# A change to a kernel

A Trainium2 kernel in Tile. Each change is traced through the code before it is run; then its result is given, and at the end why.

## The reference

~~~python
import math
import jax, jax.numpy as jnp
from jax import lax
import numpy as np
D_MODEL = 1024
BATCH = 1
SEQ = 1024
DEPTH = 1
PLE_DIM = 256
MIX_WIDTH = D_MODEL
ATTN_WIDTH = MIX_WIDTH // 2
SGU_WIDTH = MIX_WIDTH - ATTN_WIDTH
HEAD_DIM = 64
N_ATTN_HEADS = ATTN_WIDTH // HEAD_DIM
N_SGU_GROUPS = 4
SGU_GROUP_DIM = SGU_WIDTH // N_SGU_GROUPS
SGU_CHUNK = 128
DILATION_PAIRS = ((128, 1), (512, 4), (2048, 16))
QBLK = 128
D_FF = ((8 * D_MODEL + 3 * 256 - 1) // (3 * 256)) * 256
PROJ_COLS = 3 * ATTN_WIDTH + 2 * SGU_WIDTH
EPS = 1e-6
NEG = -1e30
kernel_name = "hybrid_dilated_attn_gmlp_block"
def rmsnorm(x, g):
    xf = x.astype(jnp.float32)
    y = xf * lax.rsqrt(jnp.mean(xf * xf, axis=-1, keepdims=True) + EPS)
    return (y * g.astype(jnp.float32)).astype(x.dtype)
def layernorm(x, g, b):
    xf = x.astype(jnp.float32)
    mu = jnp.mean(xf, axis=-1, keepdims=True)
    xc = xf - mu
    y = xc * lax.rsqrt(jnp.mean(xc * xc, axis=-1, keepdims=True) + EPS)
    return (y * g.astype(jnp.float32) + b.astype(jnp.float32)).astype(x.dtype)
def dilated_branch(q, k, v, slopes, window, dilation):
    B, H, S, hd = q.shape
    span = dilation * QBLK
    s_pad = -(-S // span) * span
    M = s_pad // dilation
    nb = M // QBLK
    n_steps = window // dilation
    pad = ((0, 0), (0, 0), (0, s_pad - S), (0, 0))
    def to_blocks(t):
        t = jnp.pad(t, pad).reshape(B, H, M, dilation, hd).transpose(0, 1, 3, 2, 4)
        return t.reshape(B, H, dilation, nb, QBLK, hd)
    def with_prev(t):
        prev = jnp.pad(t, ((0, 0), (0, 0), (0, 0), (1, 0), (0, 0), (0, 0)))[:, :, :, :-1]
        return jnp.concatenate([prev, t], axis=-2)
    qb = to_blocks(q)
    kc = with_prev(to_blocks(k))
    vc = with_prev(to_blocks(v))
    s = jnp.einsum('bhrnqc,bhrnkc->bhrnqk', qb, kc)
    qi = jnp.arange(QBLK)[:, None]
    ki = jnp.arange(2 * QBLK)[None, :]
    steps = QBLK + qi - ki
    blk = jnp.arange(nb)[:, None, None]
    valid = (steps >= 0) & (steps <= n_steps) & (blk * QBLK - QBLK + ki >= 0)
    dist = (jnp.clip(steps, 0, None) * dilation).astype(jnp.float32)
    bias = -slopes[:, None, None] * dist[None]
    s = s + bias[None, :, None, None]
    s = jnp.where(valid[None, None, None], s, NEG)
    mx = jnp.max(s, axis=-1, keepdims=True)
    e = jnp.exp(s - mx)
    den = jnp.sum(e, axis=-1)
    o = jnp.einsum('bhrnqk,bhrnkc->bhrnqc', e, vc) / den[..., None]
    lse = mx[..., 0] + jnp.log(den)
    o = o.reshape(B, H, dilation, M, hd).transpose(0, 1, 3, 2, 4).reshape(B, H, s_pad, hd)[:, :, :S]
    lse = lse.reshape(B, H, dilation, M).transpose(0, 1, 3, 2).reshape(B, H, s_pad)[:, :, :S]
    return o, lse
def dilated_attention(q, k, v):
    B, S, _ = q.shape
    dtype = q.dtype
    def heads(t):
        return t.reshape(B, S, N_ATTN_HEADS, HEAD_DIM).transpose(0, 2, 1, 3).astype(jnp.float32)
    qh = heads(q) * (HEAD_DIM ** -0.5)
    kh, vh = heads(k), heads(v)
    slopes = 2.0 ** (-8.0 * (jnp.arange(N_ATTN_HEADS, dtype=jnp.float32) + 1.0) / N_ATTN_HEADS)
    outs, lses = [], []
    for window, dilation in DILATION_PAIRS:
        o, l = dilated_branch(qh, kh, vh, slopes, window, dilation)
        outs.append(o)
        lses.append(l)
    w = jax.nn.softmax(jnp.stack(lses, axis=0), axis=0)
    out = jnp.sum(w[..., None] * jnp.stack(outs, axis=0), axis=0)
    return out.transpose(0, 2, 1, 3).reshape(B, S, ATTN_WIDTH).astype(dtype)
def spatial_gating(u, z, ln_g, ln_b, w_s, b_s):
    B, S, _ = u.shape
    nc = S // SGU_CHUNK
    u = jax.nn.gelu(u).reshape(B, S, N_SGU_GROUPS, SGU_GROUP_DIM)
    z = jax.nn.gelu(z).reshape(B, S, N_SGU_GROUPS, SGU_GROUP_DIM)
    z = layernorm(z, ln_g, ln_b)
    zc = z.reshape(B, nc, SGU_CHUNK, N_SGU_GROUPS, SGU_GROUP_DIM)
    causal = jnp.tril(jnp.ones((SGU_CHUNK, SGU_CHUNK), dtype=w_s.dtype))
    wm = w_s * causal[None]
    mixed = jnp.einsum('gij,bnjgc->bnigc', wm, zc) + b_s.T[None, None, :, :, None]
    out = u * mixed.reshape(B, S, N_SGU_GROUPS, SGU_GROUP_DIM)
    return out.reshape(B, S, SGU_WIDTH)
def setup_inputs(seed: int = 0) -> dict:
    key = jax.random.key(seed)
    ks = jax.random.split(key, 20)
    f32 = jnp.float32
    def nrm(k, shape, scale):
        return jax.random.normal(k, shape, f32) * scale
    def gain(k, shape):
        return 1.0 + 0.05 * jax.random.normal(k, shape, f32)
    L = DEPTH
    return {
        "x": jax.random.normal(ks[0], (BATCH, SEQ, D_MODEL), f32),
        "p": jax.random.normal(ks[1], (DEPTH, BATCH, SEQ, PLE_DIM), f32),
        "ln_pre_mix": gain(ks[2], (L, D_MODEL)),
        "w_in": nrm(ks[3], (L, D_MODEL, PROJ_COLS), D_MODEL ** -0.5),
        "sgu_ln_g": gain(ks[4], (L, SGU_GROUP_DIM)),
        "sgu_ln_b": nrm(ks[5], (L, SGU_GROUP_DIM), 0.02),
        "w_spatial": nrm(ks[6], (L, N_SGU_GROUPS, SGU_CHUNK, SGU_CHUNK), SGU_CHUNK ** -0.5),
        "b_spatial": gain(ks[7], (L, N_SGU_GROUPS, SGU_CHUNK)),
        "attn_out_norm": gain(ks[8], (L, ATTN_WIDTH)),
        "sgu_out_norm": gain(ks[9], (L, SGU_WIDTH)),
        "w_out": nrm(ks[10], (L, MIX_WIDTH, D_MODEL), MIX_WIDTH ** -0.5),
        "ln_post_mix": gain(ks[11], (L, D_MODEL)),
        "ln_pre_ffn": gain(ks[12], (L, D_MODEL)),
        "w_gate_up": nrm(ks[13], (L, D_MODEL, 2 * D_FF), D_MODEL ** -0.5),
        "w_down": nrm(ks[14], (L, D_FF, D_MODEL), D_FF ** -0.5),
        "ln_post_ffn": gain(ks[15], (L, D_MODEL)),
        "w_pe_gate": nrm(ks[16], (L, D_MODEL, D_MODEL), D_MODEL ** -0.5),
        "b_pe_gate": nrm(ks[17], (L, D_MODEL), 0.02),
        "w_pe_proj": nrm(ks[18], (L, PLE_DIM, D_MODEL), PLE_DIM ** -0.5),
    }
def reference(x, p, ln_pre_mix, w_in, sgu_ln_g, sgu_ln_b, w_spatial, b_spatial,
              attn_out_norm, sgu_out_norm, w_out, ln_post_mix, ln_pre_ffn, w_gate_up,
              w_down, ln_post_ffn, w_pe_gate, b_pe_gate, w_pe_proj):
    h = x
    splits = [ATTN_WIDTH, 2 * ATTN_WIDTH, 3 * ATTN_WIDTH, 3 * ATTN_WIDTH + SGU_WIDTH]
    for i in range(DEPTH):
        a = rmsnorm(h, ln_pre_mix[i])
        proj = a @ w_in[i]
        q, k, v, u, z = jnp.split(proj, splits, axis=-1)
        attn = dilated_attention(q, k, v)
        sgu = spatial_gating(u, z, sgu_ln_g[i], sgu_ln_b[i], w_spatial[i], b_spatial[i])
        groups = jnp.concatenate([rmsnorm(attn, attn_out_norm[i]),
                                  rmsnorm(sgu, sgu_out_norm[i])], axis=-1)
        mixed = groups @ w_out[i]
        h = h + rmsnorm(mixed, ln_post_mix[i])
        f = rmsnorm(h, ln_pre_ffn[i])
        g, up = jnp.split(f @ w_gate_up[i], 2, axis=-1)
        y = (jax.nn.silu(g) * up) @ w_down[i]
        h = h + rmsnorm(y, ln_post_ffn[i])
        gate = jax.nn.sigmoid(h @ w_pe_gate[i] + b_pe_gate[i])
        h = h + gate * (p[i] @ w_pe_proj[i])
    return h
_drawn_inputs = setup_inputs
def setup_inputs(seed=0):
    import zlib
    import numpy as np
    out = dict(_drawn_inputs(seed))
    spreads = {}
    factors = {'sgu_ln_g': 15.116, 'sgu_ln_b': 30.38, 'b_pe_gate': 29.152, 'b_spatial': 4.555}
    for name, (base, spread) in spreads.items():
        noise = np.random.default_rng([zlib.crc32(name.encode()), seed]).standard_normal(out[name].shape)
        drawn = base * np.exp(spread * noise) if base else spread * noise
        out[name] = __import__('jax').numpy.asarray(drawn.astype(out[name].dtype))
    for name, factor in factors.items():
        out[name] = (out[name] * factor).astype(out[name].dtype)
    return out
~~~

## The kernel

This version passes the check below. Parts that the changes do not touch are left out, as marked.

~~~python
import bisect
import heapq
from contextlib import ExitStack
import numpy as np
import concourse.bass as bass
import concourse.tile as tile
from concourse import mybir
from concourse._compat import with_exitstack
F32 = mybir.dt.float32
F32R = mybir.dt.float32r
AF = mybir.ActivationFunctionType
ALU = mybir.AluOpType
PSUM = bass.MemoryType.PSUM
P = 128
S = 1024
D = 1024
NT = S // P
KT = D // P
H = 8
HD = 64
AW = 512
FF = 2816
NN = FF // P
NG = NN // 2
PLE = 256
EPS = 1e-6
NEG = -1e30
DILATIONS = ((128, 1), (512, 4), (2048, 16))
LO, HI = slice(0, 512), slice(512, 1024)
ADD, SUB, MUL = ALU.add, ALU.subtract, ALU.mult
class Buf:
    def __init__(self, kind, shape, dt, name, group):
        self.kind, self.shape, self.dt, self.name, self.group = kind, shape, dt, name, group
        n = int(np.prod(shape[1:]))
        self.unit = n if kind == "P" else max(1, n // 64)
        self.idx = np.arange(n).reshape(shape[1:])
        self.seen, self.real, self.left, self.born, self.last, self.slot = [], None, 0, None, None, None
        self.until, self.ahead = 0.0, 0
class Ref:
    def __init__(self, buf, path, idx, parts, dt):
        self.buf, self.path, self.idx, self.parts, self.dt = buf, path, idx, parts, dt
    def __getitem__(self, key):
        key = key if isinstance(key, tuple) else (key,)
        a, b, _ = key[0].indices(self.parts[1] - self.parts[0])
        parts = (self.parts[0] + a, self.parts[0] + b)
        return Ref(self.buf, self.path + (lambda v: v[key],), self.idx[key[1:]], parts, self.dt)
    def then(self, f, idx=None, dt=None):
        return Ref(self.buf, self.path + (f,), self.idx if idx is None else idx, self.parts, dt or self.dt)
    def f32(self):
        return self.then(lambda v: v.bitcast(F32), dt=F32)
    def split(self, n):
        idx = self.idx.reshape(-1, n)
        return self.then(lambda v: v.rearrange("p (k n) -> p k n", n=n), idx)
    def flat(self):
        return self.then(lambda v: v.rearrange("p a b -> p (a b)"), self.idx.reshape(-1))
    def over(self, k):
        return self.then(lambda v: v.unsqueeze(1).to_broadcast([P, k, v.shape[-1]]))
    def along(self, n):
        return self.then(lambda v: v.unsqueeze(2).to_broadcast([P, v.shape[-1], n]))
    def ap(self):
        v = self.buf.real
        for f in self.path:
            v = f(v)
        return v
    def mask(self):
        m = 0
        for i in np.unique(self.idx // self.buf.unit):
            m |= 1 << int(i)
        q = 0
        for i in range(self.parts[0] // 32, (self.parts[1] + 31) // 32):
            q |= 1 << i
        return m, q
    @property
    def psum(self):
        return self.buf.kind == "P"
    @property
    def n(self):
        return self.idx.size
# ... lines 79 to 81 left out
LATENCY = {"tensor": 0.06, "vector": 0.04, "scalar": 0.04, "gpsimd": 0.09, "sync": 0.12}
TABLES = {AF.Exp: 1, AF.Gelu_apprx_tanh: 2, AF.Silu: 3, AF.Sigmoid: 4}
class Graph:
    CAP = {"M": 47, "S": 14, "T": 28, "P": 8}
    BYTES = {"M": 4096, "S": 2048, "T": 32}
    MARGIN = 0.25
    WINDOW = 400
    LOOK = {"tensor": 80, "vector": 40, "scalar": 40, "gpsimd": 20, "sync": 12}
    def __init__(self):
        self.ops, self.all, self.uid, self.limits, self.rank = [], [], 0, {}, 0
    def buf(self, kind, shape, dt=F32, group=None):
        self.uid += 1
        b = Buf(kind, list(shape), dt, f"{kind.lower()}_{self.uid}", group)
        return Ref(b, (), b.idx, (0, shape[0]), dt)
    def call(self, engine, what, *args, after=(), **kw):
        o = Op()
        o.i, o.what, o.args, o.kw = len(self.ops), what, args, kw
        o.engines = (engine,) if isinstance(engine, str) else engine
        refs = [v for v in args if isinstance(v, Ref)]
        outs = [kw[k] for k in ("out", "accum_out") if isinstance(kw.get(k), Ref)]
        if "out" not in kw and refs and isinstance(args[0], Ref):
            outs.insert(0, refs.pop(0))
        ins = refs + [v for k, v in kw.items() if isinstance(v, Ref) and k not in ("out", "accum_out")]
        return self.add(o, outs, ins, after)
    def add(self, o, outs, ins, after):
        deps = {id(x): x for x in after}
        o.new = []
# ... lines 109 to 135 left out
    def price(self, o, outs, ins):
        o.cost, o.port, o.table, o.bytes, o.sure = {}, {}, None, 0, 0.0
        n = max([v.n for v in outs[:1] + ins[:1]])
        for e in o.engines:
# ... lines 140 to 178 left out
            o.cost[e], o.port[e] = (busy, done), port
    def order(self):
        ops = self.ops
        n = len(ops)
        for o in ops:
            o.waits = len(o.deps)
            for d in o.deps:
                d.users.append(o)
# ... lines 187 to 195 left out
        group = {}
        engines = ("tensor", "vector", "scalar", "gpsimd", "sync")
        at = dict.fromkeys(engines, 0.0)
# ... lines 199 to 248 left out
        for o in ops:
            o.start = None
            if not o.waits:
                release(o)
        left = n
        while left:
# ... lines 255 to 264 left out
            for e in engines:
                if at[e] > now + 1e-9 or not waiting[e]:
                    continue
                o = pick(e, now)
# ... lines 269 to 307 left out
                for u in o.users:
                    u.waits -= 1
                    if not u.waits:
                        release(u)
                heapq.heappush(events, at[e])
                heapq.heappush(events, now + 0.02)
        return sorted(ops, key=lambda o: (o.start, o.i))
    def issue(self, tc, ctx):
        nc = tc.nc
        pools = {}
        for k in self.CAP:
            space = {"space": PSUM} if k == "P" else {}
            pools[k] = ctx.enter_context(tc.tile_pool(name=f"pool_{k.lower()}", bufs=1, **space))
        fixed = ctx.enter_context(tc.tile_pool(name="fixed", bufs=1))
        for b in self.all:
            if b.kind == "C":
                b.real = fixed.tile(b.shape, b.dt, name=b.name)
            elif b.kind == "D":
                b.real = tc.dram_tile(b.shape, b.dt, name=b.name)
        for o in self.order():
            for b in o.new:
                b.real = pools[b.kind].tile(b.shape, b.dt, tag=f"{b.kind.lower()}{b.slot}", name=b.name)
            real = lambda v: v.ap() if isinstance(v, Ref) else v
            getattr(getattr(nc, o.engine), o.what)(
                *[real(v) for v in o.args], **{k: real(v) for k, v in o.kw.items()}
            )
@with_exitstack
def hybrid_block(ctx: ExitStack, tc, a, out):
    G = Graph()
    def M(dt=F32, shape=(P, 1024), group=None):
        return G.buf("M", shape, dt, group)
    def SM(dt=F32, shape=(P, 512), group=None):
        return G.buf("S", shape, dt, group)
    def PB(shape=(P, 512), group=None):
        return G.buf("P", shape, F32, group)
    def T1(n=1):
        return G.buf("T", (P, 8))[:, :n]
    def C(shape):
        return G.buf("C", shape)
    def DR(shape):
        return G.buf("D", shape)
    def pe(what, *args, **kw):
        return G.call("tensor", what, *args, **kw)
    def dve(what, **kw):
        return G.call("vector", what, **kw)
    def load(dst, src, rate=1.0):
        o = G.call("sync", "dma_start", dst, src)
        o.bytes /= rate
        return o
    def tt(dst, x, y, op=ADD, engines="vector"):
        return G.call(engines, "tensor_tensor", out=dst, in0=x, in1=y, op=op)
    def copy(dst, src):
        return G.call("scalar", "copy", dst, src)
    def act(dst, src, f, **kw):
        return G.call("scalar", "activation", dst, src, f, **kw)
    def split(hi, lo, x, engines="vector"):
        copy(hi, x)
        tt(lo, x, hi.f32(), SUB, engines)
    EITHER = ("vector", "gpsimd")
    AFTER = {}
    w_in, w_out, w_gu, w_dn = (a[n][0] for n in ("w_in", "w_out", "w_gate_up", "w_down"))
    w_pg, w_pp = a["w_pe_gate"][0], a["w_pe_proj"][0]
    def rows(w, k0, nk, c0, ncol):
        return w[k0 * P : (k0 + nk) * P, c0 : c0 + ncol].rearrange("(k p) n -> p k n", p=P)
    def piece_a(w, c0, kk):
        return (512, [rows(w, 4 * kk + 2 * i, 2, c0, 512) for i in range(2)])
    def piece_2(w, c0, c1):
        return (256, [[rows(w, 4 * i, 4, c, P) for c in (c0, c1)] for i in range(2)])
    def piece_r(w, k0):
        return (1024, [rows(w, k0 + i, 1, 0, 1024) for i in range(2)])
    def load_raw(piece, group="raw"):
        n, parts = piece
        raws = []
# ... lines 381 to 389 left out
        return raws
    def split_raw(raws, n, engines="vector", gains=None):
        got = []
        for raw in raws:
# ... lines 394 to 404 left out
    def weights(piece, gains=None):
        return split_raw(load_raw(piece), piece[0], "vector", gains)
    ident, mhalf = C([P, P]), C([P, 8])
    G.call("vector", "memset", mhalf, -0.5)
    def bcast(dst, src):
        load(dst, src.partition_broadcast(P), 0.55)
    def rstd_from(ssq, n, count):
        r, r2 = T1(n), T1(n)
        G.call("gpsimd", "tensor_scalar", out=r, in0=ssq, scalar1=1.0 / count, scalar2=EPS, op0=MUL, op1=ADD)
        tt(r2, r, mhalf[:, :n], ALU.pow, "gpsimd")
        return r2
    def sumsq(x, junk):
        acc = T1()
        act(junk, x, AF.Square, accum_out=acc)
        return acc
    def norm_apply(dst, x, rstd, g):
        dve("scalar_tensor_tensor", out=dst, in0=x, scalar=rstd, in1=g, op0=MUL, op1=MUL)
    def transposed(src, n, group=None):
        ps = PB((P, n, P), group)
        for j in range(n):
            pe("transpose", ps[:, j, :], src[:, j * P : (j + 1) * P], ident)
        return ps
    def mm3(ps, l, r, first, last, **kw):
        pe("matmul", ps, l[0], r[0], start=first, stop=False, **kw)
        pe("matmul", ps, l[0], r[1], start=False, stop=False, **kw)
        pe("matmul", ps, l[1], r[0], start=False, stop=last, **kw)
    def gemm(ps, terms):
        for i, (l, r) in enumerate(terms):
            mm3(ps, l, r, i == 0, i == len(terms) - 1)
        return ps
    def run(gen):
        for _ in gen:
            pass
    class Feat:
        def __init__(self):
            self.t, self.half = {}, {}
        def put(self, key, t, src):
            if key not in self.t:
                self.t[key] = [tuple(M(F32R, (P, 2, 512)) for _ in range(2)) for _ in range(2)]
            c = slice((t % 4) * P, (t % 4 + 1) * P)
            for i in range(2):
                copy(self.t[key][i][0][:, :, c], src[:, 2 * i : 2 * i + 2, :])
            for i in range(2):
                hi, lo = self.t[key][i]
                tt(lo[:, :, c], src[:, 2 * i : 2 * i + 2, :], hi[:, :, c].f32(), SUB)
        def tok(self, key, t, k):
            c = slice((t % 4) * P, (t % 4 + 1) * P)
            return tuple(x[:, k % 2, c] for x in self.t[key][k // 2])
        def wide(self, key, k):
            return tuple(x[:, k % 2, :] for x in self.t[key][k // 2])
        def first(self, t, halves):
            if t % 2 == 0:
                self.half[t] = [M(F32, (P, 2, 512)) for _ in range(2)]
            for j, v in enumerate(halves):
                ps = transposed(v, 4)
                copy(self.half[t // 2 * 2][j][:, t % 2], ps.flat())
                self.put(1 + j, t, ps)
# ... lines 462 to 474 left out
    def winograd_b(q, b, tmp):
        if q == 6:
            tt(b(0, 1), b(1, 1), b(0, 1), SUB)
            tt(b(0, 0), b(0, 1), b(0, 0))
        if q == 5:
            tt(tmp, b(1, 1), b(0, 0), SUB)
            tt(b(1, 0), b(1, 0), b(0, 0), SUB)
        return tmp if q == 5 else b(*{1: (0, 0), 2: (1, 0), 3: (1, 1), 4: (1, 0), 6: (0, 0), 7: (0, 1)}[q])
    ORDER = (1, 2, 6, 5, 7, 3, 4)
# ... lines 484 to 489 left out
    def x_load(t):
        xts[t] = M()
        load(xts[t], x[t * P : (t + 1) * P, :])
# ... lines 493 to 502 left out
        ps = PB()
        pe("matmul", ps, ones, g_raw[:, cs], start=True, stop=True)
        G.call("vector", "tensor_copy", g_pre[:, cs], ps)
    A = Feat()
    def x_chain(t):
        xt, xn = xts.pop(t), [SM(), SM()]
        rstd = rstd_from(sumsq(xt, M()), 1, D)
        for v, cs in zip(xn, (LO, HI)):
            norm_apply(v, xt[:, cs], rstd, g_pre[:, cs])
        (A.first if t < 4 else A.second)(t, xn)
    def v_out(t, terms):
        v = SM()
        copy(v, gemm(PB(), [(A.tok(q, t, k), w[k]) for q, w in terms for k in range(4)]))
        load(vd[t * P : (t + 1) * P], v)
# ... lines 517 to 547 left out
        ps = PB((P, 4, P))
# ... lines 549 to 555 left out
    def z_norm(z):
        mv = T1(8).split(2)
        for g in range(4):
            st = T1(6)
            dve("bn_stats", out=st, in_=z[:, g, :])
            dve("bn_aggr", out=mv[:, g, :], in_=st)
        rs = rstd_from(mv[:, :, 1], 4, 1.0)
        for g in range(4):
            dve("tensor_scalar", out=z[:, g, :], in0=z[:, g, :], scalar1=mv[:, g, 0:1], scalar2=rs[:, g : g + 1],
                op0=SUB, op1=MUL)
        tt(z, z, lng.over(4), MUL)
        tt(z, z, lnb.over(4), ADD)
    def mix(t, z, u):
        ps = PB((P, 4, P))
        for g in range(4):
            pe("matmul", ps[:, g, :], wmT[:, g, :], z[:, g, :], start=True, stop=True)
        for g in range(4):
            ug = u[:, g * P : (g + 1) * P]
            dve("scalar_tensor_tensor", out=ug, in0=ps[:, g, :], scalar=bsp[:, g : g + 1], in1=ug, op0=ADD, op1=MUL)
        load(sgud[t * P : (t + 1) * P], u)
    def in_products(c0, c1, mm):
        raws = {}
        for q in ORDER:
# ... lines 579 to 587 left out
            for k in range(4):
                tmp = SM() if q == 5 else None
                w = winograd_b(q, lambda j, c: raws[j, c][k // 2][:, k % 2 * 512 : k % 2 * 512 + 512], tmp)
                hl = M(F32R, (P, 2, 512), "whl")
                split(hl[:, 0], hl[:, 1], w)
                for i in range(4):
                    mm(q, banks[i], i, k, q in (1, 2, 5) and k == 0, k == 3, hl)
            yield q, banks
    zs, us = {}, {}
    def zu_mm(q, ps, i, k, first, last, hl):
        mm3(ps, A.tok(q, i, k), (hl[:, 0], hl[:, 1]), first, last, skip_group_check=True)
    def gelu(v, src):
        AFTER["gelu"] = act(v, src, AF.Gelu_apprx_tanh)
    for q, banks in in_products(2048, 1536, zu_mm):
        for i in range(4):
            if q in (1, 6, 5):
                v, t = {1: (zs, i), 6: (us, i), 5: (us, i + 4)}[q]
                v[t] = SM()
                copy(v[t], banks[i])
            elif q == 4:
                zs[i + 4] = SM()
                gelu(zs[i + 4], banks[i])
            else:
                v = {2: zs, 3: us}.get(q, us)[i + 4 * (q == 7)]
                tt(v, banks[i], v)
                gelu(v, v)
            if q in (2, 4):
                z_norm(zs[i + 4 * (q == 4)].split(P))
            if q in (3, 4):
                t = i + 4 * (q == 4)
                mix(t, zs.pop(t).split(P), us.pop(t))
    qf, kf = [M() for _ in range(4)], [M() for _ in range(4)]
    def qk_mm(q, ps, i, k, first, last, hl):
        cs = slice(i * P, (i + 1) * P)
        mm3(ps, (hl[:, 0, cs], hl[:, 1, cs]), A.wide(q, k), first, last, skip_group_check=True)
    for q, banks in in_products(0, AW, qk_mm):
        for i in range(4):
            dst = {1: qf[i][:, LO], 2: qf[i][:, LO], 6: kf[i][:, LO], 3: kf[i][:, LO],
                   5: kf[i][:, HI], 7: kf[i][:, HI], 4: qf[i][:, HI]}[q]
            if q in (1, 6, 5, 4):
                copy(dst, banks[i])
            else:
                tt(dst, banks[i], dst)
    qk = {}
    def prepare(pr):
        (qh, ql), (kh, kl) = hl = [(M(F32R), M(F32R)) for _ in range(2)]
        for cs in (LO, HI):
            G.call("scalar", "mul", qh[:, cs], qf[pr][:, cs], HD**-0.5)
            dve("scalar_tensor_tensor", out=ql[:, cs], in0=qf[pr][:, cs], scalar=HD**-0.5, in1=qh[:, cs].f32(),
                op0=MUL, op1=SUB)
            split(kh[:, cs], kl[:, cs], kf[pr][:, cs])
        top, bot = slice(0, HD), slice(HD, P)
        q1, k1, l1 = M(F32R), M(F32R), M(F32R)
        for dst, src in ((k1, kh), (l1, kl)):
            load(dst[bot].f32(), src[bot].f32(), 0.75)
            load(dst[top].f32(), src[bot].f32(), 0.75)
        load(q1[bot].f32(), qh[bot].f32(), 0.75)
        load(q1[top].f32(), ql[bot].f32(), 0.75)
        load(kh[bot].f32(), kh[top].f32(), 0.75)
        load(kl[bot].f32(), kl[top].f32(), 0.75)
        load(qh[bot].f32(), ql[top].f32(), 0.75)
        qk[pr] = ((qh, kh, kl), (q1, k1, l1))
    den, rden = C([P, H, NT]), C([P, H, NT])
    G.call("vector", "memset", den, 0.0)
    att = {}
    def unit(pr, hh, Pq, vhl, bias):
        h = 2 * pr + hh
        q2, k2, l2 = qk[pr][hh]
        es = []
        for i in (2 * Pq, 2 * Pq + 1):
            n = P * (i + 1)
            e = M() if Pq > 1 or not es else es[0][:, 512:]
            qs = slice(i * P, (i + 1) * P)
            prev = None
            for c0 in range(0, n, 512):
                c1 = min(n, c0 + 512)
                ps = PB(group="score")[:, : c1 - c0]
                pe("matmul", ps, q2[:, qs], k2[:, c0:c1], start=True, stop=False)
                pe("matmul", ps, q2[:, qs], l2[:, c0:c1], start=False, stop=True)
                m = T1()
                o = (7 - i) * P
                dve("tensor_tensor_reduce", out=e[:, c0:c1], in0=ps, in1=bias[:, o + c0 : o + c1], scale=-1.0,
                    scalar=3.0e38 if prev is None else prev, op0=ADD, op1=ALU.min, accum_out=m)
                prev = m
            AFTER["exp"] = act(e[:, :n], e[:, :n], AF.Exp, bias=prev, scale=-1.0,
                               accum_out=den[:, h, i : i + 1], after=[AFTER["gelu"]])
            es.append(e)
        nj = 2 * Pq + 2
        po = PB(group="av")[:, :256]
        for b in range(nj // 2):
            ps = PB((P, 2, 256), "turn")
            for jj in range(2):
                j = 2 * b + jj
                for ii in range(1 if j == nj - 1 else 0, 2):
                    c = (ii if j < nj - 1 else 0) * P
                    pe("transpose", ps[:, jj, c : c + P], es[ii][:, j * P : (j + 1) * P], ident)
            w = 512 if b < nj // 2 - 1 else 384
            eh, el = SM(F32R, (P, 2, 256)), SM(F32R, (P, 2, 256))
            split(eh.flat()[:, :w], el.flat()[:, :w], ps.flat()[:, :w])
            for jj in range(2):
                j = 2 * b + jj
                lone = j == nj - 1
                for s, ee in ((0, eh), (1, el)):
                    pe("matmul", po[:, P:] if lone else po, vhl[:, j, :],
                       ee[:, jj, :P] if lone else ee[:, jj, :], start=j == 0 and s == 0, stop=lone and s == 1)
        oT = SM()[:, :256]
        copy(oT, po)
        pt = PB((P, 2, P), "turn")
        for ii in range(2):
            pe("transpose", pt[:, ii, :], oT[:, ii * P : (ii + 1) * P], ident)
        t0 = 2 * Pq
        dve("reciprocal", out=rden[:, h, t0 : t0 + 2], in_=den[:, h, t0 : t0 + 2])
        if Pq not in att:
            att[Pq] = M(F32, (P, 2, AW))
        c = pr * P + hh * HD
        dst = att[Pq][:, :, c : c + HD]
        copy(dst, pt[:, :, HD:])
        tt(dst, pt[:, :, :HD], dst)
        tt(dst, dst, rden[:, h, t0 : t0 + 2].along(HD), MUL)
    gain = {}
    def group_chain(v, junk):
        rstd = rstd_from(sumsq(v, junk), 1, AW)
        hl = M(F32R, (P, 2, 4, P))
        split(hl[:, 0], hl[:, 1], transposed(v, 4))
        return rstd, hl
    def half_terms(hl, wp):
        return [((hl[:, 0, k], hl[:, 1, k]), wp[k]) for k in range(4)]
    ws, wa, part = [], [], {}
    def gated(t):
        if t == 0:
            ws.extend(weights(piece_a(w_out, nh * 512, 1), sgu_gain) for nh in range(2))
        v = SM()
        load(v, sgud[t * P : (t + 1) * P])
        part[t] = M()
        rstd, hl = group_chain(v, part[t][:, LO])
        for nh, cs in enumerate((LO, HI)):
            act(part[t][:, cs], gemm(PB(group="fill"), half_terms(hl, ws[nh])), AF.Copy, scale=rstd)
            yield 12
    p, wpp = a["p"][0][0], []
    def ple(t):
        if t == 0:
            wpp.extend(weights(piece_r(w_pp, 0)))
        pt = SM()[:, :PLE]
        load(pt, p[t * P : (t + 1) * P, :])
        ps = PB((P, 2, P), "fill")
        for k in range(2):
            pe("transpose", ps[:, k, :], pt[:, k * P : (k + 1) * P], ident)
        pair = SM(F32R, (P, 2, PLE))
        split(pair[:, 0], pair[:, 1], ps.flat())
        for cs in (LO, HI):
            ps = gemm(PB(group="fill"), [
                (tuple(pair[:, i, k * P : (k + 1) * P] for i in range(2)), tuple(v[:, cs] for v in wpp[k]))
                for k in range(2)
            ])
            pp = SM()
            copy(pp, ps)
            load(ppd[t * P : (t + 1) * P, cs], pp)
            yield 7
    F, kept = Feat(), {}
    def attn_out(t):
        if t == 0:
            wa.extend(weights(piece_a(w_out, nh * 512, 0), attn_gain) for nh in range(2))
            for n, src in (("post", "ln_post_mix"), ("ffn", "ln_pre_ffn")):
                gain[n] = M()
                bcast(gain[n], a[src][0])
        rstd, hl = group_chain(att[t // 2][:, t % 2], SM())
        for nh, cs in enumerate((LO, HI)):
            ps = gemm(PB(), half_terms(hl, wa[nh]))
            dve("scalar_tensor_tensor", out=part[t][:, cs], in0=ps, scalar=rstd, in1=part[t][:, cs], op0=MUL, op1=ADD)
    def h_chain(t):
        xt, f, m = M(), M(), part[t]
        load(xt, x[t * P : (t + 1) * P, :])
        norm_apply(m, m, rstd_from(sumsq(m, f), 1, D), gain["post"])
        tt(m, m, xt, ADD, EITHER)
        load(h1d[t * P : (t + 1) * P], m)
        norm_apply(m, m, rstd_from(sumsq(m, f), 1, D), gain["ffn"])
        kept[t] = m
    raws, early, y_even = {}, {}, []
    def halves_of(t):
        m = kept.pop(t)
        return m[:, LO], m[:, HI]
    def block(n, q):
        tmp = SM(F32, (P, 4, P)) if q == 5 else None
        return winograd_b(q, lambda j, c: raws[n][j].split(2 * P)[:, :, c * P : (c + 1) * P], tmp)
    def product(n, q, s, ps, first):
        hl = M(F32R, (P, 2, 4, P), "whl")
        split(hl[:, 0], hl[:, 1], s)
        for k in range(4):
            mm3(ps, (hl[:, 0, k], hl[:, 1, k]), F.wide(q, k), first and k == 0, k == 3,
                skip_group_check=True)
    def first_products(n):
        both = M(F32, (P, 2, 512))
        p1, gate0 = early[n] = both[:, 0], both[:, 1]
        raw = M(F32, (P, 8, P), "raw")
        load(raw, rows(w_gu, 0, 8, n * P, P))
        ps = PB()
        product(n, 1, raw[:, :4], ps, True)
        copy(p1, ps)
        yield 12
        ps = PB()
        product(n, 2, raw[:, 4:], ps, True)
        tt(gate0, ps, p1)
        yield 12
    def gate_up(n):
        raws[n] = load_raw(piece_2(w_gu, n * P, FF + n * P))
        if n in early:
            (u, gate0), one, p1 = early.pop(n), PB(), None
            p1, u = u, SM()
        else:
            one, two, u, gate0, p1 = PB(), PB(), SM(), SM(), None
            product(n, 1, block(n, 1), one, True)
            copy(u, one)
            product(n, 2, block(n, 2), two, True)
            tt(gate0, two, u)
        act(gate0, gate0, AF.Silu, after=[AFTER["exp"]])
        def read(dst, ps):
            if p1 is None:
                copy(dst, ps)
            else:
                tt(dst, ps, p1)
        product(n, 6, block(n, 6), one, p1 is not None)
        read(u, one)
        three, up1, gate1 = PB(), SM(), SM()
        product(n, 5, block(n, 5), three, True)
        read(up1, three)
        product(n, 7, block(n, 7), one, False)
        tt(up1, one, up1)
        product(n, 3, block(n, 3), three, False)
        tt(u, three, u)
        tt(gate0, gate0, u, MUL)
        product(n, 4, block(n, 4), one, False)
        if p1 is not None:
            tt(gate1, one, p1)
        AFTER["silu"] = act(gate1, one if p1 is None else gate1, AF.Silu)
        tt(gate1, gate1, up1, MUL)
        g = slice((n // 2) * P, (n // 2 + 1) * P)
        if n % 2 == 0:
            y_even[:] = gate0, gate1
            load(sd[1][g], gate0)
        else:
            (e0, e1), (y0, y1) = y_even, (gate0, gate1)
            load(sd[2][g], y0)
            load(sd[4][g], y1)
            s1, s2, s4 = SM(), SM(), SM()
            for q, dst, v, w, op in ((5, s1, e1, y1, ADD), (7, e1, e0, e1, SUB), (6, s2, s1, e0, SUB),
                                     (3, s4, y0, s2, SUB)):
                tt(dst, v, w, op)
                load(sd[q][g], dst)
    def chain(*gens):
        for g in gens:
            yield from g
    def feed(fill, n):
        while n > 0:
            got = next(fill, None)
            if got is None:
                return
            n -= got
    def attention(pr, fills, then=()):
        v = M(F32, (P, 8, P))
        load(v, vd[:, pr * P : (pr + 1) * P].then(lambda x: x.rearrange("(j p) c -> p j c", p=P)))
        biases, vhls = [], []
        for hh in range(2):
            b = M()
            load(b, a["c_bias"][2 * pr + hh])
            biases.append(b)
            vhl = M(F32R, (P, 8, P))
            split(vhl[:, :, 0:HD], vhl[:, :, HD:], v[:, :, hh * HD : (hh + 1) * HD])
            vhls.append(vhl)
        for Pq in range(4):
            for hh in range(2):
                unit(pr, hh, Pq, vhls[hh], biases[hh])
                for fill, share in fills:
                    feed(fill, share * (4 * Pq + 3) / 72.0)
            for t in then[Pq : Pq + 1]:
                t()
    others = chain(*(ple(t) for t in range(NT)), *(gated(t) for t in range(NT)))
    def rows_out(*ts):
        for t in ts:
            attn_out(t)
            h_chain(t)
    prepare(0)
    for pr in range(3):
        attention(pr, [(others, (40, 60, 110)[pr])], [lambda: None, lambda: None, lambda: prepare(pr + 1)])
    attention(3, [(others, 104)], (lambda: None, lambda: rows_out(0, 1), lambda: rows_out(2, 3)))
    run(others)
    ahead = chain(*(first_products(n) for n in range(5)))
    for t in range(4):
        rows_out(t + 4)
        F.first(t, halves_of(t))
    feed(ahead, 24)
    for t in range(4, NT):
        feed(ahead, 24)
        F.second(t, halves_of(t))
    for n in range(NN):
        gate_up(n)
    acc, w_raw = [M() for _ in range(NT)], {}
    USED = {1: ((0, 0),), 2: ((1, 0),), 6: ((0, 1), (1, 1))}
    one = [PB() for _ in range(4)]
    for q in ORDER:
        if q in (2, 5):
            two = [PB() for _ in range(4)]
        banks = two if q in (2, 5, 3) else one
        for g in range(NG):
            for j, c in USED.get(q, ()):
                cs = slice(c * 512, (c + 1) * 512)
                if (g, j) not in w_raw:
                    w_raw[g, j] = M()
                load(w_raw[g, j][:, cs], w_dn[(2 * g + j) * P : (2 * g + j + 1) * P, cs])
            tmp = SM() if q == 5 else None
            s = winograd_b(q, lambda j, c: w_raw[g, j][:, c * 512 : (c + 1) * 512], tmp)
            if g % 2 == 0:
                n = min(2, NG - g)
                r = M(F32, (P, 2, 512), "raw")
                load(r[:, :n], sd[q][g * P : (g + n) * P].then(lambda v: v.rearrange("(g p) c -> p g c", p=P)))
            sv, tv = M(F32R, (P, 2, 512), "whl"), M(F32R, (P, 2, 512), "whl")
            split(sv[:, 0], sv[:, 1], r[:, g % 2])
            split(tv[:, 0], tv[:, 1], s)
            for i in range(4):
                mm3(banks[i], tuple(sv[:, h, i * P : (i + 1) * P] for h in range(2)), (tv[:, 0], tv[:, 1]),
                    g == 0 and q in (1, 2, 5), g == NG - 1, skip_group_check=True)
        for i in range(4):
            low, high = acc[i], acc[4 + i]
            dst = {1: low[:, LO], 2: low[:, LO], 6: low[:, HI], 3: low[:, HI],
                   5: high[:, HI], 7: high[:, HI], 4: high[:, LO]}[q]
            if q in (1, 6, 5, 4):
                copy(dst, banks[i])
            else:
                tt(dst, banks[i], dst)
# ... lines 916 to 919 left out
    def ffn_out(t):
        y, h1, pp = acc[t], M(), M()
        load(h1, h1d[t * P : (t + 1) * P])
        load(pp, ppd[t * P : (t + 1) * P])
        norm_apply(y, y, rstd_from(sumsq(y, M()), 1, D), g_pf)
        tt(y, y, h1)
        hT = M(F32R, (P, 8, P)), M(F32R, (P, 8, P))
        for kk in range(2):
            hi, lo = (v[:, 4 * kk : 4 * kk + 4] for v in hT)
            split(hi, lo, transposed(y[:, kk * 512 : (kk + 1) * 512], 4))
        return y, hT, pp
    def embed(t, nh, n, h2, hT, pp):
        for c in range(0, 512, n):
            cs = slice(nh * 512 + c, nh * 512 + c + n)
            ps, gate = PB()[:, :n], SM()[:, :n]
            gemm(ps, [((hT[0][:, k], hT[1][:, k]), tuple(w[:, c : c + n] for w in wpg[nh][k])) for k in range(KT)])
            tt(gate, ps, b_pe[:, cs])
            act(gate, gate, AF.Sigmoid, after=[AFTER["silu"]])
            tt(gate, pp[:, cs], gate, MUL)
            tt(gate, gate, h2[:, cs])
            load(out[0][t * P : (t + 1) * P, cs], gate)
    h2s = [ffn_out(t) for t in range(4)]
    for nh in range(2):
        for t in range(4):
            embed(t, nh, 512, *h2s[t])
    h2s = [ffn_out(t) for t in range(4, NT)]
    for t in range(4, NT):
        for nh in range(2):
            embed(t, nh, 256 if t == NT - 1 and nh else 512, *h2s[t - 4])
    G.limits = {"raw": 8, "whl": 10, "wsum": 3, "fill": 2, "score": 3, "av": 2, "turn": 2}
    with tc.manual_schedule():
        G.issue(tc, ctx)
def shape_constants():
    row = np.arange(P)[:, None]
    col = np.arange(S)[None, :]
    dist = row + (S - P) - col
    count = sum(
        ((dist >= 0) & (dist % d == 0) & (dist <= w)).astype(np.int64) for w, d in DILATIONS
    )
    logc = np.where(count > 0, np.log(np.maximum(count, 1)), NEG)
    slopes = 2.0 ** -(np.arange(H) + 1.0)
    return {
        "c_causal": np.triu(np.ones((P, P), np.float32)),
        "c_ident": np.eye(P, dtype=np.float32),
        "c_bias": (logc - slopes[:, None, None] * dist).astype(np.float32),
    }
_INS = ['x', 'p', 'ln_pre_mix', 'w_in', 'sgu_ln_g', 'sgu_ln_b', 'w_spatial', 'b_spatial',
        'attn_out_norm', 'sgu_out_norm', 'w_out', 'ln_post_mix', 'ln_pre_ffn', 'w_gate_up',
        'w_down', 'ln_post_ffn', 'w_pe_gate', 'b_pe_gate', 'w_pe_proj']
def kernel(**inputs):
    import concourse.bacc as bacc
    from concourse.bass_utils import run_bass_kernel_spmd
    nc = bacc.Bacc("TRN2", target_bir_lowering=False, num_devices=1, dynamic_dma_scratch_size=1024)
    arrays, aps = {}, {}
    given = {n: np.ascontiguousarray(inputs[n]) for n in _INS}
    given.update(shape_constants())
    for name, v in given.items():
        arrays[f"in_{name}"] = v
        aps[name] = nc.dram_tensor(f"in_{name}", v.shape, mybir.dt.from_np(v.dtype), kind="ExternalInput").ap()
    out = nc.dram_tensor("out_0", (1, S, D), F32, kind="ExternalOutput").ap()
    with tile.TileContext(nc) as tc:
        hybrid_block(tc, aps, out)
    r = run_bass_kernel_spmd(nc, [arrays], core_ids=[0])
    return r.results[0]["out_0"]
~~~

## The check

Each version is built for the chip and then run in the instruction-level simulator with its race detector on. The run must end, and the outputs must be finite and agree with the reference within bounds. A version can fail by a data race, a semaphore race, a deadlock, NaN or inf, wrong values, a read of memory that it has not written, or a refusal by the build. The simulator fills memory that was never written with NaN and refuses most reads of bytes that still belong to an earlier tile. Tile gives a tile its slot at its first write; tiles of one tag take their slots in the order in which the code first writes them, while other ready work may be reordered; a deadlock over slots is found when the kernel is built.

## Change 1, to the kernel above

~~~diff
--- before.py
+++ after.py
@@ -647,63 +647,118 @@
         load(kl[bot].f32(), kl[top].f32(), 0.75)
         load(qh[bot].f32(), ql[top].f32(), 0.75)
         qk[pr] = ((qh, kh, kl), (q1, k1, l1))
-    den, rden = C([P, H, NT]), C([P, H, NT])
-    G.call("vector", "memset", den, 0.0)
-    att = {}
+    den, rden = C([P, H, 4]), C([P, H, 4])
+    att, far, stats = {}, {}, {}
+    std = [DR([4 * S]) for _ in range(4)]
+    def softmax(ps, e, bias, nmax, dsum):
+        dve("tensor_tensor_reduce", out=e, in0=ps, in1=bias, scale=-1.0, scalar=3.0e38, op0=ADD, op1=ALU.min,
+            accum_out=nmax)
+        AFTER["exp"] = act(e, e, AF.Exp, bias=nmax, scale=-1.0, accum_out=dsum, after=[AFTER["gelu"]])
+    def passes(ps, q, k, l):
+        pe("matmul", ps, q, k, start=True, stop=False)
+        pe("matmul", ps, q, l, start=False, stop=True)
     def unit(pr, hh, Pq, vhl, bias):
         h = 2 * pr + hh
         q2, k2, l2 = qk[pr][hh]
-        es = []
-        for i in (2 * Pq, 2 * Pq + 1):
-            n = P * (i + 1)
-            e = M() if Pq > 1 or not es else es[0][:, 512:]
-            qs = slice(i * P, (i + 1) * P)
-            prev = None
-            for c0 in range(0, n, 512):
-                c1 = min(n, c0 + 512)
-                ps = PB(group="score")[:, : c1 - c0]
-                pe("matmul", ps, q2[:, qs], k2[:, c0:c1], start=True, stop=False)
-                pe("matmul", ps, q2[:, qs], l2[:, c0:c1], start=False, stop=True)
-                m = T1()
-                o = (7 - i) * P
-                dve("tensor_tensor_reduce", out=e[:, c0:c1], in0=ps, in1=bias[:, o + c0 : o + c1], scale=-1.0,
-                    scalar=3.0e38 if prev is None else prev, op0=ADD, op1=ALU.min, accum_out=m)
-                prev = m
-            AFTER["exp"] = act(e[:, :n], e[:, :n], AF.Exp, bias=prev, scale=-1.0,
-                               accum_out=den[:, h, i : i + 1], after=[AFTER["gelu"]])
-            es.append(e)
-        nj = 2 * Pq + 2
+        e, at, blocks = M(), 0, {}
+        for ii, i in enumerate((2 * Pq, 2 * Pq + 1)):
+            j0 = 0 if Pq < 2 else 3 if i == 4 else 4
+            n = (i + 1 - j0) * P
+            qs, ks = slice(i * P, (i + 1) * P), slice(j0 * P, (i + 1) * P)
+            ps = PB(group="score")[:, :n]
+            passes(ps, q2[:, qs], k2[:, ks], l2[:, ks])
+            if Pq < 2:
+                nmax, dsum = T1(), den[:, h, i : i + 1]
+            else:
+                c = 4 * hh + i - 4
+                nmax, dsum = (v[:, c : c + 1] for v in stats[pr][:2])
+            softmax(ps, e[:, at : at + n], bias[:, 512:768] if i == 4 else bias[:, 512 - n : 512], nmax, dsum)
+            for j in range(j0, i + 1):
+                blocks.setdefault(j, {})[ii] = e[:, at + (j - j0) * P : at + (j - j0 + 1) * P]
+            at += n
         po = PB(group="av")[:, :256]
-        for b in range(nj // 2):
-            ps = PB((P, 2, 256), "turn")
-            for jj in range(2):
-                j = 2 * b + jj
-                for ii in range(1 if j == nj - 1 else 0, 2):
-                    c = (ii if j < nj - 1 else 0) * P
-                    pe("transpose", ps[:, jj, c : c + P], es[ii][:, j * P : (j + 1) * P], ident)
-            w = 512 if b < nj // 2 - 1 else 384
-            eh, el = SM(F32R, (P, 2, 256)), SM(F32R, (P, 2, 256))
-            split(eh.flat()[:, :w], el.flat()[:, :w], ps.flat()[:, :w])
-            for jj in range(2):
-                j = 2 * b + jj
-                lone = j == nj - 1
+        order = sorted(blocks, key=lambda j: (len(blocks[j]) < 2, j))
+        for b in range(0, len(order), 3 if Pq == 2 else 2):
+            ps = PB((P, 4, P), "turn")
+            places, n = [], 0
+            for j in order[b : b + (3 if Pq == 2 else 2)]:
+                for ii in sorted(blocks[j]):
+                    pe("transpose", ps[:, n + ii - min(blocks[j]), :], blocks[j][ii], ident)
+                places.append((j, min(blocks[j]), n, len(blocks[j])))
+                n += len(blocks[j])
+            eh, el = SM(F32R, (P, 4, P)), SM(F32R, (P, 4, P))
+            split(*(v.flat()[:, : n * P] for v in (eh, el, ps)))
+            for j, i0, at, w in places:
                 for s, ee in ((0, eh), (1, el)):
-                    pe("matmul", po[:, P:] if lone else po, vhl[:, j, :],
-                       ee[:, jj, :P] if lone else ee[:, jj, :], start=j == 0 and s == 0, stop=lone and s == 1)
+                    pe("matmul", po[:, i0 * P : (i0 + w) * P], vhl[:, j, :], ee.flat()[:, at * P : (at + w) * P],
+                       start=j == order[0] and s == 0, stop=j == order[-1] and s == 1)
         oT = SM()[:, :256]
         copy(oT, po)
-        pt = PB((P, 2, P), "turn")
-        for ii in range(2):
-            pe("transpose", pt[:, ii, :], oT[:, ii * P : (ii + 1) * P], ident)
-        t0 = 2 * Pq
-        dve("reciprocal", out=rden[:, h, t0 : t0 + 2], in_=den[:, h, t0 : t0 + 2])
         if Pq not in att:
             att[Pq] = M(F32, (P, 2, AW))
         c = pr * P + hh * HD
         dst = att[Pq][:, :, c : c + HD]
+        turn_back(oT, dst, 2)
+        if Pq < 2:
+            t0 = 2 * Pq
+            dve("reciprocal", out=rden[:, h, t0 : t0 + 2], in_=den[:, h, t0 : t0 + 2])
+            tt(dst, dst, rden[:, h, t0 : t0 + 2].along(HD), MUL)
+    def turn_back(oT, dst, n):
+        pt = PB((P, n, P), "turn")
+        for ii in range(n):
+            pe("transpose", pt[:, ii, :], oT[:, ii * P : (ii + 1) * P], ident)
         copy(dst, pt[:, :, HD:])
         tt(dst, pt[:, :, :HD], dst)
-        tt(dst, dst, rden[:, h, t0 : t0 + 2].along(HD), MUL)
+    def far_unit(pr, hh, vc, bias):
+        q2, k2, l2 = qk[pr][hh]
+        e, ps = SM(F32, (P, 4, P)), PB((P, 4, P), "score")
+        for c in range(4):
+            passes(ps[:, c, :], q2[:, 512 + c :: 4], k2[:, c:512:4], l2[:, c:512:4])
+        for c in range(4):
+            nmax, dsum = (v[:, 4 * hh + c : 4 * hh + c + 1] for v in stats[pr][2:])
+            softmax(ps[:, c, :], e[:, c, :], bias[:, 768:896], nmax, dsum)
+        ps = PB((P, 4, P), "turn")
+        for c in range(4):
+            pe("transpose", ps[:, c, :], e[:, c, :], ident)
+        eh, el = SM(F32R, (P, 4, P)), SM(F32R, (P, 4, P))
+        split(eh.flat(), el.flat(), ps.flat())
+        po = PB((P, 4, P), "av")
+        for c in range(4):
+            pe("matmul", po[:, c, :], vc[:, c, :], eh[:, c, :], start=True, stop=False)
+            pe("matmul", po[:, c, :], vc[:, c, :], el[:, c, :], start=False, stop=True)
+        oT = SM()
+        copy(oT.then(lambda v: v.rearrange("p (s c) -> p c s", c=4)), po)
+        turn_back(oT, far[pr][:, :, hh * HD : (hh + 1) * HD], 4)
+    def merge(pr):
+        nm1, d1, nmf, df = stats.pop(pr)
+        for x, v in enumerate((nmf, df)):
+            load(std[pr][x * S : (x + 1) * S].then(lambda u: u.rearrange("(h s c) -> s h c", h=2, c=4)),
+                 v.then(lambda u: u.rearrange("p (h c) -> p h c", c=4)))
+        rows16 = SM()[:16, :P]
+        load(rows16, std[pr][: 2 * S].then(lambda u: u.rearrange("(r p) -> r p", p=P)))
+        ps = PB(group="turn")[:, :16]
+        pe("transpose", ps, rows16, ident[:16, :16])
+        nm2, d2, nm, w1, w2 = (T1(8) for _ in range(5))
+        G.call("vector", "tensor_copy", nm2, ps[:, :8])
+        G.call("vector", "tensor_copy", d2, ps[:, 8:])
+        tt(nm, nm1, nm2, ALU.min)
+        for w, v, d in ((w1, nm1, d1), (w2, nm2, d2)):
+            tt(w, nm, v, SUB)
+            AFTER["exp"] = act(w, w, AF.Exp, after=[AFTER["gelu"]])
+            tt(d, d, w, MUL)
+        tt(d1, d1, d2)
+        dve("reciprocal", out=d1, in_=d1)
+        o2 = far.pop(pr)
+        for w in (w1, w2):
+            tt(w, w, d1, MUL)
+        heads = lambda v: v.then(lambda u: u.rearrange("p t (h d) -> p t h d", d=HD))
+        for k in range(2):
+            wide = lambda w, k=k: w.then(lambda u: u.rearrange("p (h t) -> p t h", t=4)[:, 2 * k : 2 * k + 2, :]
+                                         .unsqueeze(3).to_broadcast([P, 2, 2, HD]))
+            o1, of = heads(att[2 + k][:, :, pr * P : (pr + 1) * P]), heads(o2[:, 2 * k : 2 * k + 2, :])
+            tt(o1, o1, wide(w1), MUL)
+            tt(of, of, wide(w2), MUL)
+            tt(o1, o1, of)
     gain = {}
     def group_chain(v, junk):
         rstd = rstd_from(sumsq(v, junk), 1, AW)
@@ -842,24 +897,35 @@
             if got is None:
                 return
             n -= got
-    def attention(pr, fills, then=()):
+    def attention(pr, fills, then):
         v = M(F32, (P, 8, P))
         load(v, vd[:, pr * P : (pr + 1) * P].then(lambda x: x.rearrange("(j p) c -> p j c", p=P)))
         biases, vhls = [], []
         for hh in range(2):
-            b = M()
+            b = M()[:, :896]
             load(b, a["c_bias"][2 * pr + hh])
             biases.append(b)
             vhl = M(F32R, (P, 8, P))
             split(vhl[:, :, 0:HD], vhl[:, :, HD:], v[:, :, hh * HD : (hh + 1) * HD])
             vhls.append(vhl)
-        for Pq in range(4):
+        vcs = []
+        for vhl in vhls:
+            vcd, vc = DR([512, P]), SM(F32R, (P, 4, P))
+            load(vcd.then(lambda u: u.rearrange("(j p) d -> p j d", p=P)), vhl[:, :4, :].f32())
+            load(vc.f32(), vcd.then(lambda u: u.rearrange("(s c) d -> s c d", c=4)))
+            vcs.append(vc)
+        stats[pr], far[pr] = [T1(8) for _ in range(4)], SM(F32, (P, 4, P))
+        for step in (0, 1, "far", 2, 3):
             for hh in range(2):
-                unit(pr, hh, Pq, vhls[hh], biases[hh])
+                if step == "far":
+                    far_unit(pr, hh, vcs[hh], biases[hh])
+                else:
+                    unit(pr, hh, step, vhls[hh], biases[hh])
                 for fill, share in fills:
-                    feed(fill, share * (4 * Pq + 3) / 72.0)
-            for t in then[Pq : Pq + 1]:
-                t()
+                    feed(fill, share * {0: 3, 1: 7, "far": 5, 2: 4, 3: 7}[step] / 52.0)
+            if step in then:
+                then[step]()
+        merge(pr)
     others = chain(*(ple(t) for t in range(NT)), *(gated(t) for t in range(NT)))
     def rows_out(*ts):
         for t in ts:
@@ -867,8 +933,8 @@
             h_chain(t)
     prepare(0)
     for pr in range(3):
-        attention(pr, [(others, (40, 60, 110)[pr])], [lambda: None, lambda: None, lambda: prepare(pr + 1)])
-    attention(3, [(others, 104)], (lambda: None, lambda: rows_out(0, 1), lambda: rows_out(2, 3)))
+        attention(pr, [(others, (40, 60, 110)[pr])], {1: lambda: prepare(pr + 1)})
+    attention(3, [(others, 104)], {"far": lambda: rows_out(0, 1), 2: lambda: rows_out(2, 3)})
     run(others)
     ahead = chain(*(first_products(n) for n in range(5)))
     for t in range(4):
@@ -951,17 +1017,20 @@
         G.issue(tc, ctx)
 def shape_constants():
     row = np.arange(P)[:, None]
-    col = np.arange(S)[None, :]
-    dist = row + (S - P) - col
-    count = sum(
-        ((dist >= 0) & (dist % d == 0) & (dist <= w)).astype(np.int64) for w, d in DILATIONS
-    )
-    logc = np.where(count > 0, np.log(np.maximum(count, 1)), NEG)
     slopes = 2.0 ** -(np.arange(H) + 1.0)
+    def bias(dist, keep=True):
+        count = sum(((dist >= 0) & (dist % d == 0) & (dist <= w) & keep).astype(np.int64) for w, d in DILATIONS)
+        logc = np.where(count > 0, np.log(np.maximum(count, 1)), NEG)
+        return logc - slopes[:, None, None] * dist
+    own = row + 3 * P - np.arange(4 * P)[None, :]
+    near = row + P - np.arange(2 * P)[None, :]
+    far = 4 * P + 4 * (row - np.arange(P)[None, :])
     return {
         "c_causal": np.triu(np.ones((P, P), np.float32)),
         "c_ident": np.eye(P, dtype=np.float32),
-        "c_bias": (logc - slopes[:, None, None] * dist).astype(np.float32),
+        "c_bias": np.concatenate(
+            [bias(own), bias(near, (near % 4 != 0) | (np.arange(2 * P) >= P)[None, :]), bias(far)], axis=2
+        ).astype(np.float32),
     }
 _INS = ['x', 'p', 'ln_pre_mix', 'w_in', 'sgu_ln_g', 'sgu_ln_b', 'w_spatial', 'b_spatial',
         'attn_out_norm', 'sgu_out_norm', 'w_out', 'ln_post_mix', 'ln_pre_ffn', 'w_gate_up',
~~~

### Trace

1. Hunks in order.
 - `den, rden` shrink to `[P, H, 4]`; the memset of `den` goes. New: `far`, `stats`, `std` (four DRAM buffers `[4*S]`).
 - `unit` is rewritten: one `e` tile, a `blocks` map, PSUM groups "score", "turn", "av".
 - New: `turn_back`, `far_unit` (strided q/k columns, `vc`) and `merge` (T tiles, DRAM round trip, "turn" bank).
 - `attention`: 896-column bias, `vcd`/`vc`, four `stats` tiles and a `far` tile per pair, five steps.
 - Callers: `prepare` and `rows_out` move.
 - `c_bias` becomes `[8, 128, 512+256+128]`.

2. Does the key split cover every pair once? Queries below 512 keep all key tiles. Tile 4 takes tile 4 whole, and tile 3 only where `near % 4 != 0`. Tiles 5 to 7 take tiles 4..i. `far` takes keys 0..511 with distance `4*P + 4*(r-s)`, all multiples of 4.
 For tile 5 the smallest distance to key 511 is 129, outside the window of 128, so only multiples of 4 remain, and those are in `far`. For tile 4, distance 128 and other multiples of 4 are in `far`, and its count includes `dist <= w` for window 128. Each pair is counted once. Every far row has s=r at distance 512, so none is fully masked.

3. Bias slices. i=7: j0=4, n=512, `bias[:, 0:512]`; column x means distance row+384-x, and query 896+row minus key 512+x gives the same. i=5: n=256, `bias[:, 256:512]` gives row+128-x, matching. i=0: n=128, `bias[:, 384:512]` gives row-x. i=4: near, row+128-x with keys from tile 3. All agree. `bias[:, 768:896]` is the far part. The load into `M()[:, :896]` equals the constant's width.

4. Capacity of `e` (1024 columns): Pq=0 uses 128+256=384, Pq=1 384+512=896, Pq=2 256+256=512, Pq=3 384+512=896. It fits.

5. Transposes and the "av" group. Pq=0: order [0,1], three blocks. Pq=1: [0,1], then [2,3], with four and three. Pq=2: blocks 3:{0}, 4:{0,1}, 5:{1}, order [4,3,5], batch of three, 2+1+1=4 blocks. Pq=3: [4,5], [6,7], with four and three. `PB((P,4,P))` is 2 KiB, one bank.
 `start` falls on `order[0]`, which always has w=2, so 256 columns are opened by the first matmul. Later ones accumulate: j=3 onto 0:128, j=5 onto 128:256. `stop` falls on the right half only, as the removed `po[:, P:] if lone` did. By the Trainium skill's PSUM page, last_mm has no observable effect on hardware, and among these matmuls only the start clears bits. The split reads exactly `n * P` written columns.

6. Several starts in one bank in `far_unit`: `passes(ps[:, c, :], ...)` starts four groups in one "score" bank. Could c=1's start clear c=0's bits mid-group? A "P" buffer has `unit = n`, so all its columns share one mask bit, and same-buffer writes carry the same mask. The tracker in `add` is partly left out. In program order each group ends with its second matmul before the next starts; a PSUM start clears bits, not data, so finished columns survive. `po` in the far unit follows the same pattern.

7. Strided operands: `q2[:, 512 + c :: 4]` with c=3 covers 515..1023, 128 elements; `k2[:, c:512:4]` also 128. Dim 0 stays the partition, so the pattern is a plain element step. The matmul output is [128,128]. Query 512+c+4r meets key c+4s.

8. `vc`: `vcd` row j*128+p receives `vhl[p, j]`; reading `"(s c) d -> s c d"` places token 4s+c at `vc[s, c]`. That matches the key order in `e` after transposition. Both are Ref arguments, so the second load depends on the first through the DRAM buffer, and both views cover all 512 rows. Writing an F32R tile by `.f32()` DMA is what `prepare` does for `k1`.

9. Output order: `copy(oT ... "p (s c) -> p c s", po)` puts po[c, s] at 4s+c, so `oT` is in token order, and `turn_back(..., 4)` writes `far[pr]` for tiles 4..7. Shapes are [P,4,64] on both sides.

10. Removed memset: does `accum_out` need a zero? `sumsq` sends `accum_out=acc` into a fresh T tile with no memset, so accumulation replaces. `den[:, h, t0:t0+2]` for t0 of 0 or 2 has both columns written before the reciprocal. For Pq≥2 `den` is not touched. Closed.

11. `merge` statistics. nm1 and d1 column is 4*hh+i-4, all eight written by steps 2 and 3. nmf and df column is 4*hh+c, all eight written in "far". DRAM index h*512+s*4+c is a token index; `rows16` row x*8+h*4+t, transposed with `ident[:16, :16]` into 16 columns. `ps[:, :8]` is then nm2 by h*4+t, the layout of nm1. Only 16 partitions of `rows16` are loaded, and only those are read.

12. Merge arithmetic: stored values are negated maxima, so `ALU.min` is the joint one; nm−nm1 = m1−m ≤ 0, exp at most 1. Denominators are weighted and summed, then inverted; o1·w1+of·w2 is the merged softmax. The Pq≥2 outputs are left undivided before this, as required.

13. 1-D `std`: `np.arange(1).reshape([])`, and indexing with an empty tuple gives a NumPy scalar; `//`, `np.unique` and `.size` all work on it. Rows are tracked through `parts` (0..1024, 1024..2048, 0..2048), which overlap properly. `price` and `fits` are partly left out, so their treatment of it is not visible.

14. Operands of the merge products: `[P,2,2,HD]` for att (t step 512, h step 64, d step 1) and for `wide` (t 1, h 4, d 0). That is three free dims. The Trainium skill's DVE scalar-operand page names the two-tensor layout as three 3-D patterns, with partitions taken separately, so three fit. The inner lambda closes over `wide`'s own k, bound at each iteration, so late evaluation is safe.

15. Moved calls. `rows_out(0, 1)` in pair 3 needs `part[0]`, `part[1]`: `ple` yields 8·14=112, `gated` 8·24=192. Step weights sum to 26, two heads make 52, so each pair feeds its full share. After three pairs at least 210 is consumed, 98 of it from `gated`: four tiles done. `part[0..3]` exist. att[0] is complete before "far", att[1] before step 2 ends. `rows_out(4..7)` comes after `merge(3)`.

16. Slots: can the pools lock? S holds two `vc`, one `far`, and transients `e`, `eh`, `el`, `oT` against 14; T holds four stats plus five in `merge` against 28. "turn", "av" and "score" bank users are short-lived. `unit` now takes one M per pass where Pq>1 took two, though `prepare` runs a step earlier. Slot choice in `order`, `pick`, `fits` is left out, so only the rough totals close this.

17. Weighing. Indices, group flags, coverage, initialisation and ordering close. The riskiest new access is the permuted stats through `std`; it closes on `"(h s c) -> s h c"` against `"(r p) -> r p"` both giving h*512+token. Remaining doubts are slot pressure in unseen scheduler lines and the three-dim broadcast. The forecast is a pass.

Verdict before the run: it passes the check (chance of passing: 83 in 100).

### Result

The version passed the check.

## Why change 1 passed

A near version gave wrong values:

~~~text
output 0 (1, 1024, 1024): relative error 1.292e-01 (under 2e-2 is asked for); farthest at (0, 519, 247): 2.349946975708008 for 5.518407344818115
~~~

From that version to this one:

~~~diff
--- before.py
+++ after.py
@@ -754,6 +754,6 @@
         heads = lambda v: v.then(lambda u: u.rearrange("p t (h d) -> p t h d", d=HD))
         for k in range(2):
-            wide = lambda w: w.then(lambda u: u.rearrange("p (h t) -> p t h", t=4)[:, 2 * k : 2 * k + 2, :]
-                                    .unsqueeze(3).to_broadcast([P, 2, 2, HD]))
+            wide = lambda w, k=k: w.then(lambda u: u.rearrange("p (h t) -> p t h", t=4)[:, 2 * k : 2 * k + 2, :]
+                                         .unsqueeze(3).to_broadcast([P, 2, 2, HD]))
             o1, of = heads(att[2 + k][:, :, pr * P : (pr + 1) * P]), heads(o2[:, 2 * k : 2 * k + 2, :])
             tt(o1, o1, wide(w1), MUL)
~~~

`ap` applies a Ref's stored functions, in its loop `for f in self.path:`, only when `issue` calls it, after the whole graph, `merge` included, has been recorded. The rule comes from the code: a name that is used inside a function given to `then` and changes later must be bound when the Ref is made.

The place that could most easily have broken is the slice `[:, 2 * k : 2 * k + 2, :]` of the weights. `wide = lambda w, k=k:` freezes the loop value, so k=0 selects tiles 4 and 5 and k=1 selects tiles 6 and 7.

The near version has `lambda w:`, so the inner function looks up `merge`'s own `k`, which is 1 by issue time. Both passes then read `2:4`. `att[2 + k]` and `o2[:, 2 * k : 2 * k + 2, :]` are evaluated at once and stay right, so tiles 4 and 5 are scaled by the weights of tiles 6 and 7, which already carry the reciprocal denominators.

The message fits: row 519 is row 7 of tile 4 (512 to 639), in the half that k=0 handles, and the values are finite but wrong. The bytes read were written and are ordered, since the Ref that `wide` makes keeps the indices of the whole weight tile, so no race or unwritten read arises.

The trace in hindsight. Step 14 decided it: it names the late evaluation and closes it on `wide`'s own `k`. Step 17 nevertheless ranks the permuted statistics as riskiest, although the near version broke at the broadcast weights. The recounts hold: 896 columns at most in `e`, four blocks for Pq=2, 112 plus 192 of fill work, and 98 left over for four `gated` tiles.

Steps 6, 8, 13 and 16 rest partly on left-out lines of `add`, `price`, `order` and `pick`, and on a `fits` that no printed line names. The pass settles slot pressure, the one-dimensional DRAM buffer and the broadcast operand in the build and simulator; no chip run is shown.

To carry over. When a change records functions in a loop and applies them later, check that each one binds the loop variable at recording time, as `lambda w, k=k:` does here; slices evaluated at once need no such care.
